# A change to a kernel

A Trainium2 kernel in raw Bass. Each change is traced through the code before it is run; then its result is given, and at the end why.

## The inputs

From the reference program:

~~~python
D_MODEL = 1024
BATCH = 1
SEQ = 1024
DEPTH = 2
N_MIXERS = 3
EPS = 1e-6
D_FF = 4 * D_MODEL
MLSTM_HEADS = 4
MLSTM_DV = D_MODEL // MLSTM_HEADS
MLSTM_DQK = MLSTM_DV // 2
MLSTM_CHUNK = 128
GATE_SOFTCAP = 15.0
MLSTM_QK = MLSTM_HEADS * MLSTM_DQK
MLSTM_IN = 2 * MLSTM_QK + 2 * D_MODEL + 2 * MLSTM_HEADS
DIFF_HEADS = 8
DIFF_DH = D_MODEL // (2 * DIFF_HEADS)
DIFF_DV = 2 * DIFF_DH
Q_BLOCK = 128
ROPE_THETA = 10000.0
SSD_INNER = 2 * D_MODEL
SSD_HEADDIM = 64
SSD_HEADS = SSD_INNER // SSD_HEADDIM
SSD_GROUPS = 8
SSD_STATE = 128
SSD_CONV = 4
SSD_CHUNK = 128
SSD_BC = SSD_GROUPS * SSD_STATE
SSD_CONV_DIM = SSD_INNER + 2 * SSD_BC
SSD_IN = SSD_INNER + SSD_CONV_DIM + SSD_HEADS
kernel_name = 'hybrid_mlstm_diffattn_ssd_trunk'
~~~

The reference program's inputs, by name, type and shape:

~~~text
x: float32 [1, 1024, 1024]
ln_mix: float32 [2, 1024]
ln_mlp: float32 [2, 1024]
w_up: float32 [2, 1024, 4096]
w_down: float32 [2, 4096, 1024]
ln_f: float32 [1024]
mlstm_w_in: float32 [1, 1024, 3080]
mlstm_b_gate: float32 [1, 8]
mlstm_norm: float32 [1, 1024]
mlstm_w_out: float32 [1, 1024, 1024]
diff_w_in: float32 [1, 1024, 3072]
diff_lam: float32 [1, 4, 64]
diff_norm: float32 [1, 128]
diff_w_out: float32 [1, 1024, 1024]
ssd_w_in: float32 [0, 1024, 6176]
ssd_conv_w: float32 [0, 4, 4096]
ssd_conv_b: float32 [0, 4096]
ssd_dt_bias: float32 [0, 32]
ssd_A_log: float32 [0, 32]
ssd_D: float32 [0, 32]
ssd_norm: float32 [0, 2048]
ssd_w_out: float32 [0, 2048, 1024]
~~~

## The kernel

This version passes the check below. Parts that the changes do not touch are left out, as marked.

~~~python
import math
import concourse.bass as bass
from concourse import mybir
from contextlib import ExitStack
import numpy as np
D = 1024
S = 1024
P = 128
NT = D // P
HALF = S // 2
NB = S // P
DFF = 4 * D
MH = 4
MV = D // MH
MQ = MV // 2
AH = 8
EPS = 1e-6
CAP = 15.0
NEG = -1e30
# ... lines 20 to 25 stand in the diff
    inv = (np.float32(10000.0) ** (-np.arange(0, dh, 2, dtype=np.float32) / np.float32(dh))).astype(np.float32)
    ang = np.arange(S, dtype=np.float32)[None, :] * inv[:, None]
    c, s = np.cos(ang), np.sin(ang)
    return (np.concatenate([c, c, c, c], 0).astype(np.float32),
            np.concatenate([-s, s, -s, s], 0).astype(np.float32))
class Chain:
    def __init__(self, engine, sem):
        self.engine, self.sem, self.base, self.n = engine, sem, 0, 0
    def link(self, ins):
        ins.then_inc(self.sem, 1)
        self.n += 1
        self.engine.wait_ge(self.sem, self.base + self.n)
    def turn(self, start, index, per):
        self.base, self.n = start + index * per, 0
    def straight(self, start):
        self.base, self.n = start, 0
class Feed:
    def __init__(self, do, total):
        self.do, self.total, self.at = do, total, 0
    def __call__(self, n):
        end = min(self.at + n, self.total)
        self.do(self.at, end)
# ... lines 48 to 54 stand in the diff
    G_MIX = [1, 1 + 24 + 8 + 64]
    G_OUT = [g + 24 for g in G_MIX]
    G_MLP = [g + 8 for g in G_OUT]
    HID_OUT = [0, 80]
    HID_MLP = [16, 96]
    hspill = nc.dram_tensor("hspill", [P, NT, S], f32, kind="Internal").ap()
    with ExitStack() as ctx:
        def sem(name):
            return ctx.enter_context(nc.semaphore(name))
        def sb(name, shape, dt=f32, stack=ctx):
            return stack.enter_context(nc.sbuf_tensor(name, shape, dt))
        h = sb("h", [P, NT, S])
        rstd_bc = sb("rstd_bc", [P, 2, HALF])
        acc = sb("acc", [P, 2, HALF])
        relu = sb("relu", [P, 2, HALF])
        sq = sb("sq", [P, 2, HALF])
# ... lines 71 to 74 left out
        gain = sb("gain", [P, 5, NT])
# ... lines 76 to 78 left out
        small = sb("small", [P, 12, NB])
        rstd = sb("rstd", [P, NB])
# ... lines 81 to 87 stand in the diff
        w_lo = sb("w_lo", [P, 2, NT, P], f32r)
        with ExitStack() as s:
            fin = sb("fin", [P, NT, S], stack=s)
            fout = sb("fout", [P, NT, D], stack=s)
        act_hi = sb("act_hi", [P, NT, S], f32r)
        act_lo = sb("act_lo", [P, NT, S], f32r)
        with ExitStack() as s:
            x_tok = sb("x_tok", [P, NB, D], stack=s)
        with ExitStack() as s:
            m_next = sb("m_next", [P, 4, S], stack=s)
            m_cur = sb("m_cur", [P, 4, S], stack=s)
            mo = sb("mo", [P, 2, S], stack=s)
# ... lines 100 to 103 left out
            cb = sb("cb", [P, 8, P], stack=s)
        with ExitStack() as s:
            a_next = sb("a_next", [P, 3, S], stack=s)
            swap = sb("swap", [P, S], stack=s)
# ... lines 108 to 115 stand in the diff
            at = sb("at", [P, NB, P], stack=s)
        hid_hi = sb("hid_hi", [P, NT, S], f32r)
        hid_lo = sb("hid_lo", [P, NT, S], f32r)
# ... lines 119 to 132 left out
        o8 = sq[:, :, :].rearrange("p a b -> p (a b)").rearrange("p (n d) -> p n d", d=P)
        dps = ctx.enter_context(nc.psum_tensor("dps", [P, 2, HALF], f32))
        aps = ctx.enter_context(nc.psum_tensor("aps", [P, 4, HALF], f32))
# ... lines 136 to 142 stand in the diff
        half_done = sem("half_done")
        evac = sem("evac")
        act_ready = sem("act_ready")
        emit_hi = sem("emit_hi")
# ... lines 147 to 154 stand in the diff
        lam_sums, lam_exp = sem("lam_sums"), sem("lam_exp")
        gate_act, gate_dve = sem("gate_act"), sem("gate_dve")
        gt_done, gates_ready = sem("gt_done"), sem("gates_ready")
        rowsel_ready, rb_done, nm_ready = sem("rowsel_ready"), sem("rb_done"), sem("nm_ready")
# ... lines 159 to 165 stand in the diff
        vt_done, vt_ready = sem("vt_done"), sem("vt_ready")
# ... lines 167 to 173 stand in the diff
        @block.sync
        def _(sp):
            def load_panel(g, slot, src):
                sp.wait_ge(w_split, g - 1)
                sp.dma_start(w_raw[:, slot], src).then_inc(w_ld[slot], 16)
# ... lines 179 to 186 stand in the diff
            for j in range(2):
                sp.dma_start(w_raw[:, 0, :, 32 * j:32 * j + MH],
                             m_w[:, gcol0 + MH * j:gcol0 + MH * (j + 1)]
                             .rearrange("(t p) n -> p t n", p=P)).then_inc(gate_ld, 16)
            def mixer_loads(layer):
                def six(i, first=False):
                    g = G_MIX[layer] + 6 * i
                    for p in range(6):
                        if layer == 0:
                            w = m_w
                            base, step = [(1024, 256), (1152, 256), (512, 128), (0, 128),
# ... lines 198 to 204 left out
                        slot = (G_MIX[layer] + p) % 2
                        if first and layer == 0 and p == 0:
                            sp.dma_start(w_raw[:, slot], tiles(w, col)).then_inc(w_ld[slot], 16)
                        else:
                            load_panel(g + p, slot, tiles(w, col))
                        if first and p == 1:
                            sp.wait_ge(act_ready, 32 * layer + 16)
                            sp.dma_start(hspill, h[:, :, :]).then_inc(spilled, 16)
                six(0, True)
                with sp.Fori(1, 4) as i:
                    six(i)
                w = (m_w_out if layer == 0 else a_w_out)[0]
                for p in range(2):
# ... lines 218 to 224 stand in the diff
                        load_panel(G_OUT[layer] + 2 * i + p, (G_OUT[layer] + p) % 2,
                                   tiles(w, i * (2 * P) + p * P))
            def mlp_loads(layer):
                g0 = G_MLP[layer]
# ... lines 229 to 243 left out
            for n in range(NB):
                sp.wait_ge(f_out, 2 * n + 2)
                sp.dma_start(out_v[:, n], fout[:, n]).then_inc(out_st, 16)
            sp.wait_ge(out_st, 16 * NB)
# ... lines 248 to 253 stand in the diff
            nc.gpsimd.memset(ones[:, :], 1.0).then_inc(pool_chain, 1)
            pool.wait_ge(pool_chain, 4)
            nc.gpsimd.affine_select(out=ident[:, :], in_=ident[:, :], compare_op=ALU.not_equal,
                                    fill=1.0, base=0, pattern=[[-1, P]],
# ... lines 258 to 264 left out
            def split(g, slot, use, first=False):
                if not first:
                    pool.wait_ge(w_ld[slot], 16 * use)
                    pool.wait_ge(half_done, 2 * (g - 1))
                nc.gpsimd.tensor_tensor(w_hi[:, slot], w_raw[:, slot],
                                        ones[:, :].unsqueeze(1).broadcast_to([P, NT, P]),
                                        ALU.mult).then_inc(pool_chain, 1)
                pool.wait_ge(pool_chain, 5 + g)
                nc.gpsimd.tensor_tensor(w_lo[:, slot], w_raw[:, slot], w_hi[:, slot].bitcast(f32),
                                        ALU.subtract).then_inc(w_split, 1)
            pool.wait_ge(gate_ld, 32)
# ... lines 276 to 295 stand in the diff
                    last = nc.tensor.matmul(dps[:, half], w_hi[:, slot, k], rl, start=False,
                                            stop=(k == NT - 1))
                    if hook and k == 3:
                        hook()
                last.then_inc(half_done, 1)
            def dense(g0, slot0, start, end):
                for u in range(start, end):
                    p, half, k = u // 16, (u // 8) % 2, u % 8
                    g, slot = g0 + p, (slot0 + p) % 2
# ... lines 305 to 309 left out
                    nc.tensor.matmul(dps[:, half], w_hi[:, slot, k], rh, start=(k == 0), stop=False)
                    nc.tensor.matmul(dps[:, half], w_lo[:, slot, k], rh, start=False, stop=False)
                    last = nc.tensor.matmul(dps[:, half], w_hi[:, slot, k], rl, start=False, stop=(k == NT - 1))
                    if k == NT - 1:
# ... lines 314 to 319 stand in the diff
                last.then_inc(ss_done, 1)
            def broadcast_rstd(e):
                pe.wait_ge(rstd_ready, e + 1)
# ... lines 323 to 327 left out
            def first_panel(g, e, first=False):
                half_panel(g, g % 2, 0, act_hi, act_lo, act_ready, 16 * e, first=first)
# ... lines 330 to 340 stand in the diff
                A, H = (act_hi, act_lo), (hid_hi, hid_lo)
                first_panel(g0, e)
                panels(g0, s0, 2, *A, skip=1)
# ... lines 344 to 350 left out
                with pe.Fori(0, 3) as c:
                    down(c)
                    with pe.Fori(0, 4) as i:
                        panels(g0 + 16 * (c + 1) + 2 * i, s0, 2, *A)
# ... lines 355 to 361 stand in the diff
            for d in range(NT):
# ... lines 363 to 371 stand in the diff
            first_panel(G_GATE, 0, first=True)
            def gate_transposes():
# ... lines 374 to 378 left out
            def mlstm_core(hd, feed):
# ... lines 380 to 416 left out
                pe.wait_ge(hy_ready, hd + 1)
# ... lines 418 to 431 left out
            def attention_core(hd, a, feed):
                if a:
                    pe.wait_ge(oy_out, 2 * hd)
                pe.wait_ge(evac, 2 * (G_MIX[1] + 3 * hd + 3))
                for n in range(NB):
                    last = nc.tensor.transpose(mps[:, n // 4, (n % 4) * P:(n % 4 + 1) * P],
                                               a_next[:, 2, n * P:(n + 1) * P], ident[:, :])
# ... lines 439 to 444 stand in the diff
                        w = max(P * (m + 1), 2 * P)
                        for c in range(2):
                            if m >= 1:
                                pe.wait_ge(exp_done, 2 * (n - 1) + c + 1)
                            rows_ = slice(m * P, (m + 1) * P)
# ... lines 450 to 458 stand in the diff
                        m, n = s - 1, 8 * hd + s - 1
                        pe.wait_ge(comb_ready, n + 1)
# ... lines 461 to 479 left out
                pe.wait_ge(on_ready, hd + 1)
# ... lines 481 to 486 left out
            def two_heads(i, last=False):
                for a in range(2):
                    more = 0 if last and a else 3 * 16
                    g, slot = G_MIX[1] + 6 * i + 3 * (a + 1), (G_MIX[1] + 3 * (a + 1)) % 2
# ... lines 491 to 508 left out
        def _(act):
            for e, src in enumerate([ln_mix[0], ln_mlp[0], ln_mix[1], ln_mlp[1], ln_f]):
                act.dma_start(gain[:, e], src.rearrange("(t p) -> p t", p=P), allow_slow_non_contiguous=True).then_inc(const_ld, 16)
# ... lines 512 to 514 left out
            for j in range(2):
                act.dma_start(gbias[32 * j:32 * j + MH, 0:1],
                              m_b[0, MH * j:MH * (j + 1)].rearrange("(p t) -> p t", t=1)).then_inc(const_ld, 16)
            act.dma_start(lam[:, :, :], a_lam[0].partition_broadcast(P)).then_inc(const_ld, 16)
            act.wait_ge(const_ld, 16 * 10)
# ... lines 520 to 546 stand in the diff
                for d in range(NT):
                    for half in range(2):
                        emit(e, d, half, 16 * e + 2 * d + half,
                             evac, 2 * (g + d) + half + 1)
            def mlp(layer):
                g0 = G_MLP[layer]
                def up(c, f, u):
                    for half in range(2):
                        n = 64 * layer + 16 * c + 2 * f + half
                        act.wait_ge(evac, 2 * (g0 + 16 * c + f) + half + 1)
                        act.wait_ge(hid_ready, HID_MLP[layer] + 16 * c + 2 * f + half - 1)
# ... lines 558 to 564 stand in the diff
                            up(c, 2 * i + p, p)
                emissions(2 * layer + 2, g0 + 56)
            act.wait_ge(lam_sums, 1)
            nc.scalar.activation(lamc[:, 0:2], lamc[:, 2:4], ACT.Exp).then_inc(lam_exp, 1)
# ... lines 569 to 575 stand in the diff
                                         bias=gbias[32:32 + MH, 1:2]))
            ch.link(nc.scalar.activation(g_ex, g_tf, ACT.Exp, scale=-CAP))
            nc.scalar.activation(g_nlf, g_ex, ACT.Ln, bias=1.0)
            nc.scalar.activation(g_li, g_ti, ACT.Copy, scale=CAP).then_inc(gate_act, 1)
            act.wait_ge(gate_dve, 1)
            nc.scalar.activation(g_out[32:32 + MH], g_afloor, ACT.Exp)
            nc.scalar.activation(g_out[64:64 + MH], g_akey, ACT.Exp)
# ... lines 583 to 589 stand in the diff
                nc.scalar.activation(mo[:, :, :], mo[:, :, :], ACT.Sigmoid).then_inc(sig_ready, 1)
                act.wait_ge(nm_ready, hd + 1)
                for s in range(NB + 1):
                    if s < NB:
# ... lines 594 to 598 left out
                        nc.scalar.activation(vt[:, b, 0:MV], aps[:, b, P:3 * P], ACT.Copy).then_inc(v_ready, 1)
# ... lines 600 to 603 left out
                    if s >= 1:
                        c, n, b = s - 1, 8 * hd + s - 1, (s - 1) % 2
                        act.wait_ge(n_done, n + 1)
# ... lines 607 to 625 stand in the diff
                    for q, r in enumerate([32, 0, 96, 64]):
                        act.dma_start(to[32 * q:32 * q + 32], a_next[r:r + 32, j]).then_inc(swapped[j], 16)
                act.wait_ge(vt_done, hd + 1)
                for j in range(2):
                    last = nc.scalar.activation(vtok[:, 4 * j:4 * j + 4],
                                                mps[:, j].rearrange("p (n d) -> p n d", d=P), ACT.Copy)
# ... lines 632 to 641 stand in the diff
                        for t in range(BATCHES[m]):
                            u = BEFORE[m] + t
# ... lines 644 to 647 left out
                            nc.scalar.activation(at[:, 3 * t:3 * t + k],
                                                 mps[:, u % 2, 0:k * P].rearrange("p (n d) -> p n d", d=P),
                                                 ACT.Copy).then_inc(t_out, 1)
                    if s < NB:
                        m, n = s, 8 * hd + s
                        w = P * (m + 1)
                        for c in range(2):
# ... lines 655 to 657 left out
                            nc.scalar.activation(ee[:, c, 0:w], flat(aps[:, 2 * c:2 * c + 2])[:, 0:w],
                                                 ACT.Exp, bias=small[:, 7 + c, m:m + 1],
                                                 accum_out=small[:, 9 + c, m:m + 1]).then_inc(exp_done, 1)
                    if s >= 1:
# ... lines 662 to 664 left out
                        nc.scalar.activation(o8[:, m], mps[:, 0, 3 * P:4 * P], ACT.Copy,
                                             scale=small[:, 11, m:m + 1])
# ... lines 667 to 689 stand in the diff
                                    AX.X, ALU.add).then_inc(lam_sums, 1)
            nc.vector.tensor_scalar(gbias[0:4, 1:2], gbias[0:4, 0:1], 1.0 / CAP, None, ALU.mult)
            nc.vector.tensor_scalar(gbias[32:36, 1:2], gbias[32:36, 0:1], 1.0 / CAP, None, ALU.mult)
            ch.link(nc.vector.tensor_scalar(again[:, 1:2], again[:, 0:1], 1.0 - LAM_INIT, None, ALU.mult))
            dve.wait_ge(lam_exp, 1)
            ch.link(nc.vector.tensor_tensor(lamc[:, 2:3], lamc[:, 1:2], lamc[:, 0:1], ALU.subtract))
            ch.link(nc.vector.tensor_scalar(lamc[:, 0:1], lamc[:, 2:3], -LAM_INIT, None, ALU.add))
            dve.wait_ge(const_ok, 4)
# ... lines 698 to 703 stand in the diff
                else:
# ... lines 705 to 721 stand in the diff
                    ch.link(nc.vector.tensor_copy(rstd_bc[:, 1], aps[:, 1]))
            def take(g, half, dst, scale=1.0):
                dve.wait_ge(half_done, 2 * g + half + 1)
                nc.vector.scalar_tensor_tensor(dst, dps[:, half], scale, rstd_bc[:, half], ALU.mult,
                                               ALU.mult).then_inc(evac, 1)
            def add_h(g, d, half):
                cut = slice(half * HALF, (half + 1) * HALF)
                dve.wait_ge(half_done, 2 * g + half + 1)
                nc.vector.tensor_tensor(h[:, d, cut], h[:, d, cut], dps[:, half:half + 1] if
# ... lines 731 to 739 stand in the diff
                                                hid_hi[:, t, cut].bitcast(f32),
                                                ALU.subtract).then_inc(hid_ready, 1)
            def out_product(layer):
                nc.vector.memset(acc[:, :, :], 0.0)
                for d in range(NT):
                    dve.wait_ge(reloaded, 16 * (8 * layer + NT))
# ... lines 746 to 748 left out
            def mlp(layer):
                g0 = G_MLP[layer]
                def up(c, f):
                    for half in range(2):
                        g = g0 + 16 * c + f
                        cut = slice(half * HALF, (half + 1) * HALF)
                        dve.wait_ge(half_done, 2 * g + half + 1)
                        nc.vector.scalar_tensor_tensor(relu[:, half], dps[:, half], 0.0, rstd_bc[:, half],
                                                       ALU.max, ALU.mult).then_inc(evac, 1)
                        dve.wait_ge(sq_ready, 64 * layer + 16 * c + 2 * f + half + 1)
                        nc.vector.tensor_tensor(hid_lo[:, ds(f, 1), cut], sq[:, half:half + 1],
                                                hid_hi[:, ds(f, 1), cut].bitcast(f32),
                                                ALU.subtract).then_inc(hid_ready, 1)
# ... lines 762 to 779 left out
            for d in range(NT):
                dve.wait_ge(xt_done, d + 1)
                for half in range(2):
                    nc.vector.tensor_copy(h[:, d, half * HALF:(half + 1) * HALF],
                                          aps[:, 2 * (d % 2) + half]).then_inc(xt_copied, 1)
# ... lines 785 to 790 stand in the diff
                                        rstd_bc[0:32 + MH, half], ALU.mult).then_inc(evac, 1)
            nc.vector.memset(g_out, 0.0)
# ... lines 793 to 798 stand in the diff
                last = nc.vector.tensor_tensor_scan(out=g_nb[:, chunk[c]], data0=g_nlf[:, chunk[c]],
                                                    data1=g_nlf[:, chunk[c]], initial=0.0,
                                                    op0=ALU.add, op1=ALU.max)
# ... lines 802 to 808 stand in the diff
                end = slice((c + 1) * P - 1, (c + 1) * P)
                ch.link(nc.vector.tensor_tensor(mst[:, c + 1:c + 2], g_m[:, end], g_nb[:, end], ALU.subtract))
                nc.vector.tensor_scalar(g_astate[:, chunk[c]], g_m[:, chunk[c]], mst[:, c:c + 1], None,
                                        ALU.subtract)
# ... lines 813 to 826 stand in the diff
                                             [:, :, 32 * q:32 * q + MH])
            ch.link(last)
            nc.vector.memset(small[:, 0, 0:1], 0.0).then_inc(gates_ready, 1)
            def mlstm_core(hd, feed):
                dve.wait_ge(evac, 2 * (G_MIX[0] + 6 * hd + 4))
                nc.vector.tensor_scalar(flat(rowsel[:, :, :]), rows, ident[:, ds(hd, 1)], None,
                                        ALU.mult).then_inc(rowsel_ready, 1)
                nc.vector.tensor_scalar(selrow, rows, ident[:, ds(hd + 32, 1)], None,
                                        ALU.mult).then_inc(rowsel_ready, 1)
# ... lines 836 to 848 left out
                for s in range(NB + 1):
                    if s < NB:
# ... lines 851 to 856 left out
                        nc.vector.tensor_tensor(pm[:, b], em[:, b], aps[:, b, 3 * P:4 * P],
                                                ALU.mult).then_inc(p_ready, 1)
                        feed(3)
                    if s >= 1:
                        c, n, b = s - 1, 8 * hd + s - 1, (s - 1) % 2
                        dve.wait_ge(n_done, n + 1)
                        nc.vector.scalar_tensor_tensor(st[:, 1 - b], st[:, b],
                                                       sc[:, c // 4, (c % 4 + 1) * P - 1:(c % 4 + 1) * P],
                                                       mps[:, 0, 0:MV + 1], ALU.mult,
                                                       ALU.add).then_inc(st_ready, 1)
                        feed(2 if s < NB else 6)
                dve.wait_ge(num_out, 8 * hd + 8)
                den = hn[:, :, MV]
                ch.link(nc.vector.scalar_tensor_tensor(small[:, 7], den, -1.0, den, ALU.mult, ALU.max))
                ch.link(nc.vector.tensor_tensor(small[:, 7], small[:, 7],
                                                cols[:, 1, :, ds(hd, 1)].rearrange("p a b -> p (a b)"), ALU.max))
# ... lines 873 to 882 stand in the diff
                                        ALU.mult).then_inc(hy_ready, 1)
# ... lines 884 to 886 left out
                for j in range(2):
                    for half in range(2):
                        cut = slice(half * HALF, (half + 1) * HALF)
                        nc.vector.scalar_tensor_tensor(h[:, ds(2 * hd + j, 1), cut].rearrange("p a b -> p (a b)"),
# ... lines 891 to 897 stand in the diff
                ch.turn(start, hd, PER_HEAD)
                feed = Feed(lambda u, v: mlstm_takes(hd + 1, u, v), 6 * 16)
                mlstm_core(hd, feed)
                assert ch.n == PER_HEAD
# ... lines 902 to 914 left out
            def attention_core(hd, feed):
                dve.wait_ge(evac, 2 * (G_MIX[1] + 3 * hd + 2))
                for j, (to, partner) in enumerate([(rot[:, :], swap[:, :]), (ee[:, 0], ee[:, 1])]):
                    nc.vector.tensor_tensor(to, a_next[:, j], cosb[:, :], ALU.mult)
                    dve.wait_ge(swapped[j], 64 * hd + 64)
# ... lines 920 to 933 stand in the diff
                        w = P * (m + 1)
# ... lines 935 to 943 left out
                        ch.link(nc.vector.tensor_scalar(small[:, 1, m:m + 1], small[:, 0, m:m + 1],
                                                        small[:, 9, m:m + 1], lamc[:, 0:1], ALU.mult, ALU.mult))
                        nc.vector.scalar_tensor_tensor(ee[:, 0, 0:w], ee[:, 1, 0:w], small[:, 1, m:m + 1],
                                                       ee[:, 0, 0:w], ALU.mult, ALU.add).then_inc(comb_ready, 1)
# ... lines 948 to 957 stand in the diff
                dve.wait_ge(spilled, 32)
                for half in range(2):
                    nc.vector.tensor_scalar(flat(h[:, ds(hd, 1), half * HALF:(half + 1) * HALF]),
# ... lines 961 to 967 stand in the diff
                feed = Feed(lambda u, v: attention_takes(hd + 1, u, v), 3 * 16)
                attention_core(hd, feed)
                assert ch.n == PER_HEAD
# ... lines 971 to 977 left out
            dve.wait_ge(rstd_ready, 5)
            for n in range(NB):
                for j in range(2):
                    dve.wait_ge(ft_done, 2 * n + j + 1)
                    nc.vector.tensor_scalar(fout[:, n, j * HALF:(j + 1) * HALF], aps[:, 2 * (n % 2) + j],
                                            rstd[:, n:n + 1], None, ALU.mult).then_inc(f_out, 1)
# ... lines 984 to 998 left out
~~~

## The check

Each version is built for the chip and then run in the instruction-level simulator with its race detector on. The run must end, and the outputs must be finite and agree with the reference within bounds. A version can fail by a data race, a semaphore race, a deadlock, NaN or inf, wrong values, a read of memory that it has not written, or a refusal by the build. The simulator fills memory that was never written with NaN and refuses most reads of bytes that still belong to an earlier tile.

## Change 1, to the kernel above

~~~diff
--- before.py
+++ after.py
@@ -20,6 +20,8 @@
 BATCHES = [-(-(m + 1) // 3) for m in range(NB)]
 BEFORE = [sum(BATCHES[:m]) for m in range(NB)]
 BATCH = sum(BATCHES)
+RSQRT_LINKS = 9
+MAP = [slice(0, 64), slice(64, 128)]
 LAM_INIT = 0.8 - 0.6 * math.exp(-0.3 * 1)
 def rope_constants():
     dh = D // (2 * AH)
@@ -48,7 +50,7 @@
         self.at = end
 def trunk(nc, x, ln_mix, ln_mlp, w_up, w_down, ln_f, m_w_in, m_b, m_norm, m_w_out,
           a_w_in, a_lam, a_norm, a_w_out, cos_t, sin_t, out):
-    f32, f32r = mybir.dt.float32, mybir.dt.float32r
+    f32, f32r, i32 = mybir.dt.float32, mybir.dt.float32r, mybir.dt.int32
     ALU, ACT, AX = mybir.AluOpType, mybir.ActivationFunctionType, mybir.AxisListType
     ds = bass.ds
     G_GATE = 0
@@ -81,7 +83,6 @@
         cols = sb("cols", [P, 3, NB, MH])
         lam = sb("lam", [P, 4, 64])
         lamc = sb("lamc", [P, 4])
-        mapm = sb("mapm", [P, 2])
         mst = sb("mst", [MH, NB + 1])
         w_raw = sb("w_raw", [P, 2, NT, P])
         w_hi = sb("w_hi", [P, 2, NT, P], f32r)
@@ -108,8 +109,7 @@
             rot = sb("rot", [P, S], stack=s)
             q_hi = sb("q_hi", [P, 2, S], f32r, stack=s)
             q_lo = sb("q_lo", [P, 2, S], f32r, stack=s)
-            k_hi = sb("k_hi", [P, S], f32r, stack=s)
-            k_lo = sb("k_lo", [P, S], f32r, stack=s)
+            k_st = sb("k_st", [P, 2, S], f32r, stack=s)
             cosb = sb("cosb", [P, S], stack=s)
             sinb = sb("sinb", [P, S], stack=s)
             ee = sb("ee", [P, 2, S], stack=s)
@@ -136,7 +136,7 @@
         mps = ctx.enter_context(nc.psum_tensor("mps", [P, 2, HALF], f32))
         const_ld, cs_ld = sem("const_ld"), sem("cs_ld")
         gate_ld = sem("gate_ld")
-        x_ld = sem("x_ld")
+        x_ld = [sem(f"x_ld{j}") for j in range(4)]
         w_ld = [sem("w_ld0"), sem("w_ld1")]
         w_split = sem("w_split")
         const_ok = sem("const_ok")
@@ -147,8 +147,8 @@
         hid_ready = sem("hid_ready")
         sq_ready = sem("sq_ready")
         ysplit = sem("ysplit")
-        xt_done, xt_copied = sem("xt_done"), sem("xt_copied")
-        ss_done, ms_ready, rs_ready = sem("ss_done"), sem("ms_ready"), sem("rs_ready")
+        xt_done, xt_copied, x_added = sem("xt_done"), sem("xt_copied"), sem("x_added")
+        ss_done = sem("ss_done")
         rstd_ready, bc_done = sem("rstd_ready"), sem("bc_done")
         spilled, reloaded = sem("spilled"), sem("reloaded")
         dve_chain, act_chain, pool_chain = sem("dve_chain"), sem("act_chain"), sem("pool_chain")
@@ -159,7 +159,7 @@
         sig_ready = sem("sig_ready")
         a_done, v_ready, e_ready, p_ready = sem("a_done"), sem("v_ready"), sem("e_ready"), sem("p_ready")
         n_done, st_ready, num_out = sem("n_done"), sem("st_ready"), sem("num_out")
-        hms_ready, hrs_ready, hy_ready = sem("hms_ready"), sem("hrs_ready"), sem("hy_ready")
+        hy_ready = sem("hy_ready")
         hy_done, y_out = sem("hy_done"), sem("y_out")
         swapped = [sem("q_swapped"), sem("k_swapped")]
         rot_ready, qk_hi, qk_ready = sem("rot_ready"), sem("qk_hi"), sem("qk_ready")
@@ -167,7 +167,7 @@
         s_done, max_ready, exp_done = sem("s_done"), sem("max_ready"), sem("exp_done")
         comb_ready, t_done, t_out = sem("comb_ready"), sem("t_done"), sem("t_out")
         pv_done, o_out = sem("pv_done"), sem("o_out")
-        oms_ready, ors_ready, on_ready = sem("oms_ready"), sem("ors_ready"), sem("on_ready")
+        on_ready = sem("on_ready")
         oy_done, oy_out = sem("oy_done"), sem("oy_out")
         ft_done, f_out, out_st = sem("ft_done"), sem("f_out"), sem("out_st")
         block = ctx.enter_context(nc.Block())
@@ -179,8 +179,9 @@
             def tiles(w, col):
                 return w[:, ds(col, P)].rearrange("(t p) n -> p t n", p=P)
             x_v = x[0].rearrange("(n p) d -> p n d", p=P)
-            for n in range(NB):
-                sp.dma_start(x_tok[:, n], x_v[:, n]).then_inc(x_ld, 16)
+            for d in range(NT):
+                sp.dma_start(x_tok[:, :, d * P:(d + 1) * P],
+                             x_v[:, :, d * P:(d + 1) * P]).then_inc(x_ld[d % 4], 16)
             gcol0 = 2 * MH * MQ + 2 * D
             m_w, a_w = m_w_in[0], a_w_in[0]
             sp.wait_ge(const_ok, 1)
@@ -218,7 +219,7 @@
                     g = G_OUT[layer] + p
                     load_panel(g, g % 2, tiles(w, p * P))
                 for t in range(NT):
-                    sp.wait_ge(hid_ready, HID_OUT[layer] + 2 * t + 2)
+                    sp.wait_ge(hid_ready, HID_OUT[layer] + NT + t + 1)
                     sp.dma_start(h[:, t], hspill[:, t]).then_inc(reloaded, 16)
                 with sp.Fori(1, 4) as i:
                     for p in range(2):
@@ -248,6 +249,7 @@
         @block.gpsimd
         def _(pool):
             nc.gpsimd.memset(w_raw[:, 0], 0.0).then_inc(const_ok, 1)
+            nc.gpsimd.memset(acc[:, :, :], 0.0)
             nc.gpsimd.memset(ident[:, :], 0.0).then_inc(pool_chain, 1)
             nc.gpsimd.memset(mask_sl[:, :], 0.0).then_inc(pool_chain, 1)
             nc.gpsimd.memset(mask_qk[:, :], 0.0).then_inc(pool_chain, 1)
@@ -276,20 +278,25 @@
             split(0, 0, 0, first=True)
             pool.wait_ge(w_ld[1], 16)
             split(1, 1, 0, first=True)
+            for n in range(2 * NT):
+                pool.wait_ge(emit_hi, n + 1)
+                if n >= 2:
+                    pool.wait_ge(x_added, n - 1)
+                nc.gpsimd.tensor_tensor(acc[:, n % 2], acc[:, n % 2], sq[:, n % 2], ALU.add).then_inc(x_added, 1)
             split(2, 0, 1)
             with pool.Fori(0, (G_MLP[1] + 64 - 3) // 2) as i:
                 split(3 + 2 * i, 1, i + 2)
                 split(4 + 2 * i, 0, i + 2)
         @block.tensor
         def _(pe):
-            def half_panel(g, slot, half, hi, lo, ready=None, base=0, hook=None, first=False):
+            def half_panel(g, slot, half, hi, lo, ready=None, base=0, hook=None, first=False, by_half=False):
                 if half == 0:
                     pe.wait_ge(w_split, g + 1)
                 if not first:
                     pe.wait_ge(evac, 2 * g + half - 1)
                 for k in range(NT):
                     if ready is not None:
-                        pe.wait_ge(ready, base + 2 * k + half + 1)
+                        pe.wait_ge(ready, base + (NT * half + k if by_half else 2 * k + half) + 1)
                     rh, rl = hi[:, k, half * HALF:(half + 1) * HALF], lo[:, k, half * HALF:(half + 1) * HALF]
                     nc.tensor.matmul(dps[:, half], w_hi[:, slot, k], rh, start=(k == 0), stop=False)
                     nc.tensor.matmul(dps[:, half], w_lo[:, slot, k], rh, start=False, stop=False)
@@ -314,6 +321,8 @@
                         last.then_inc(half_done, 1)
             def sum_squares(e):
                 pe.wait_ge(act_ready, 16 * (e + 1))
+                if e == 0:
+                    pe.wait_ge(x_added, 16)
                 for j in range(NB):
                     last = nc.tensor.matmul(mps[:, 0, j:j + 1], acc[:, j // 4, (j % 4) * P:(j % 4 + 1) * P],
                                             ones[:, 0:1], start=True, stop=True)
@@ -330,11 +339,11 @@
                 sum_squares(e)
                 half_panel(g, g % 2, 1, act_hi, act_lo, act_ready, 16 * e,
                            hook=lambda: broadcast_rstd(e), first=first)
-            def panels(g, slot0, n, hi, lo, ready=None, base=0, skip=0):
+            def panels(g, slot0, n, hi, lo, ready=None, base=0, skip=0, by_half=False):
                 for p in range(skip, n):
                     for half in range(2):
                         half_panel(g + p, (slot0 + p) % 2, half, hi, lo,
-                                   ready if p == 0 else None, base)
+                                   ready if p == 0 else None, base, by_half=by_half)
             def mlp(layer):
                 g0, e = G_MLP[layer], 2 * layer + 1
                 s0 = g0 % 2
@@ -355,7 +364,7 @@
                 down(3)
             def out_product(layer):
                 g = G_OUT[layer]
-                panels(g, g % 2, 2, hid_hi, hid_lo, ready=hid_ready, base=HID_OUT[layer])
+                panels(g, g % 2, 2, hid_hi, hid_lo, ready=hid_ready, base=HID_OUT[layer], by_half=True)
                 with pe.Fori(1, 4) as i:
                     panels(g + 2 * i, g % 2, 2, hid_hi, hid_lo)
             pe.wait_ge(const_ok, 4)
@@ -363,9 +372,8 @@
                 b = 2 * (d % 2)
                 if d >= 2:
                     pe.wait_ge(xt_copied, 2 * (d - 1))
+                pe.wait_ge(x_ld[d % 4], 16 * (d // 4 + 1))
                 for n in range(NB):
-                    if d == 0:
-                        pe.wait_ge(x_ld, 16 * NB)
                     last = nc.tensor.transpose(aps[:, b + n // 4, (n % 4) * P:(n % 4 + 1) * P],
                                                x_tok[:, n, d * P:(d + 1) * P], ident[:, :])
                 last.then_inc(xt_done, 1)
@@ -439,6 +447,7 @@
                 last.then_inc(vt_done, 1)
                 feed(16)
                 pe.wait_ge(qk_ready, hd + 1)
+                pe.wait_ge(qk_hi, 6 * hd + 6)
                 for s in range(NB + 1):
                     if s < NB:
                         m, n = s, 8 * hd + s
@@ -450,9 +459,8 @@
                             for o in range(0, w, HALF):
                                 e = max(min(w, o + HALF), o + 2 * P)
                                 to = aps[:, 2 * c + o // HALF, 0:e - o]
-                                nc.tensor.matmul(to, q_hi[:, c, rows_], k_hi[:, o:e], start=True, stop=False)
-                                nc.tensor.matmul(to, q_lo[:, c, rows_], k_hi[:, o:e], start=False, stop=False)
-                                last = nc.tensor.matmul(to, q_hi[:, c, rows_], k_lo[:, o:e],
+                                nc.tensor.matmul(to, q_hi[:, c, rows_], k_st[:, c, o:e], start=True, stop=False)
+                                last = nc.tensor.matmul(to, q_lo[:, c, rows_], k_st[:, c, o:e],
                                                         start=False, stop=True)
                             last.then_inc(s_done, 1)
                     if s >= 1:
@@ -520,27 +528,21 @@
             def emit(e, d, half, n, ready, value):
                 cut = slice(half * HALF, (half + 1) * HALF)
                 act.wait_ge(ready, value)
-                if not isinstance(n, int) or n >= 2:
-                    act.wait_ge(act_ready, n - 1)
+                if n >= 2:
+                    act.wait_ge(x_added if e == 0 else act_ready, n - 1)
                 src = h[:, d, cut]
                 nc.scalar.activation(sq[:, half], src, ACT.Square)
                 to = fin if e == 4 else act_hi
                 nc.scalar.activation(to[:, d, cut], src, ACT.Copy,
                                      scale=gain[:, e, d:d + 1]).then_inc(emit_hi, 1)
-            def rsqrt(ready, value, ms, ln, out_, done, chain):
-                act.wait_ge(ready, value)
-                chain.link(nc.scalar.activation(ln, ms, ACT.Ln))
-                nc.scalar.activation(out_, ln, ACT.Exp, scale=-0.5).then_inc(done, 1)
             ch = Chain(act, act_chain)
-            def norm(e):
-                rsqrt(ms_ready, e + 1, small[:, 0], small[:, 1], small[:, 2], rs_ready, ch)
             def split_y(layer):
                 if layer == 0:
                     act.wait_ge(y_out, 4 * MH)
                 else:
                     act.wait_ge(oy_out, 2 * AH)
-                for t in range(NT):
-                    for half in range(2):
+                for half in range(2):
+                    for t in range(NT):
                         cut = slice(half * HALF, (half + 1) * HALF)
                         nc.scalar.activation(hid_hi[:, t, cut], h[:, t, cut], ACT.Copy).then_inc(ysplit, 1)
             def emissions(e, g):
@@ -558,7 +560,6 @@
                         cut = slice(half * HALF, (half + 1) * HALF)
                         nc.scalar.activation(hid_hi[:, ds(f, 1), cut], relu[:, half:half + 1], ACT.Square)
                         nc.scalar.activation(sq[:, half], relu[:, half], ACT.Square).then_inc(sq_ready, 1)
-                norm(2 * layer + 1)
                 with act.Fori(0, 4) as c:
                     with act.Fori(0, 4) as i:
                         for p in range(2):
@@ -569,7 +570,6 @@
             for d in range(NT):
                 for half in range(2):
                     emit(0, d, half, 2 * d + half, xt_copied, 2 * d + half + 1)
-            norm(0)
             act.wait_ge(evac, 2)
             ch.link(nc.scalar.activation(g_ti, g_z[0:MH], ACT.Tanh, scale=1.0 / CAP, bias=gbias[0:MH, 1:2]))
             ch.link(nc.scalar.activation(g_tf, g_z[32:32 + MH], ACT.Tanh, scale=1.0 / CAP,
@@ -583,7 +583,6 @@
             nc.scalar.activation(rows[32:32 + MH], g_astate, ACT.Exp, scale=-1.0)
             nc.scalar.activation(rows[0:MH], g_m, ACT.Copy, scale=-1.0).then_inc(gate_act, 1)
             act.wait_ge(gates_ready, 1)
-            MCH = ch.n
             def mlstm_core(hd):
                 g = G_MIX[0] + 6 * hd
                 act.wait_ge(evac, 2 * (g + 6))
@@ -607,19 +606,14 @@
                         nc.scalar.activation(hn[:, c], aps[:, 2 + b, 0:MV + 1], ACT.Copy)
                         nc.scalar.activation(mps[:, 1, b * MV:(b + 1) * MV], aps[:, 2 + b, 0:MV], ACT.Square,
                                              accum_out=small[:, 3, c:c + 1]).then_inc(num_out, 1)
-                rsqrt(hms_ready, hd + 1, small[:, 4], small[:, 5], small[:, 6], hrs_ready, ch)
             with act.Fori(0, MH) as hd:
-                ch.turn(MCH, hd, 1)
                 mlstm_core(hd)
-            ch.straight(MCH + MH)
             split_y(0)
             emissions(1, G_OUT[0])
             mlp(0)
             act.wait_ge(half_done, 2 * G_MIX[1])
             act.dma_start(cosb[:, :], cos_t).then_inc(cs_ld, 16)
             act.dma_start(sinb[:, :], sin_t).then_inc(cs_ld, 16)
-            norm(2)
-            ACH = ch.base + ch.n
             def attention_core(hd):
                 for j, to in enumerate([swap[:, :], ee[:, 1]]):
                     act.wait_ge(evac, 2 * (G_MIX[1] + 3 * hd + j + 1))
@@ -632,10 +626,12 @@
                 last.then_inc(vt_ready, 1)
                 act.wait_ge(rot_ready, 2 * hd + 1)
                 for c in range(2):
-                    last = nc.scalar.activation(q_hi[:, c], rot[:, :], ACT.Copy, scale=mapm[:, c:c + 1])
-                last.then_inc(qk_hi, 1)
+                    nc.scalar.activation(q_hi[MAP[c], c], rot[MAP[c], :], ACT.Copy).then_inc(qk_hi, 1)
                 act.wait_ge(rot_ready, 2 * hd + 2)
-                nc.scalar.activation(k_hi[:, :], ee[:, 0], ACT.Copy).then_inc(qk_hi, 1)
+                for c in range(2):
+                    nc.scalar.activation(k_st[MAP[c], c], ee[MAP[c], 0], ACT.Copy).then_inc(qk_hi, 1)
+                for c in range(2):
+                    nc.scalar.activation(q_hi[MAP[1 - c], c], rot[MAP[c], :], ACT.Copy).then_inc(qk_hi, 1)
                 for s in range(NB + 1):
                     if s >= 1:
                         m, n = s - 1, 8 * hd + s - 1
@@ -667,23 +663,15 @@
                         nc.scalar.activation(acc[:, b, 0:P], mps[:, 0, 3 * P:4 * P], ACT.Square,
                                              scale=small[:, 11, m:m + 1],
                                              accum_out=small[:, 3, m:m + 1]).then_inc(o_out, 1)
-                rsqrt(oms_ready, hd + 1, small[:, 4], small[:, 5], small[:, 6], ors_ready, ch)
             with act.Fori(0, AH) as hd:
-                ch.turn(ACH, hd, 1)
                 attention_core(hd)
-            ch.straight(ACH + AH)
             split_y(1)
             emissions(3, G_OUT[1])
             mlp(1)
-            norm(4)
         @block.vector
         def _(dve):
             dve.wait_ge(const_ld, 16 * 10)
             ch = Chain(dve, dve_chain)
-            nc.vector.memset(acc[:, :, :], 0.0)
-            for c in range(2):
-                nc.vector.memset(mapm[64 * c:64 * c + 64, c:c + 1], 1.0)
-                nc.vector.memset(mapm[64 - 64 * c:128 - 64 * c, c:c + 1], 0.0)
             ch.link(nc.vector.tensor_tensor(relu[:, 0, 0:64], lam[:, 0], lam[:, 1], ALU.mult))
             ch.link(nc.vector.tensor_tensor(relu[:, 0, 64:128], lam[:, 2], lam[:, 3], ALU.mult))
             nc.vector.tensor_reduce(lamc[:, 2:4], relu[:, 0, 0:128].rearrange("p (a b) -> p a b", a=2),
@@ -698,6 +686,11 @@
             def emit(e, d, half, n):
                 cut = slice(half * HALF, (half + 1) * HALF)
                 dve.wait_ge(emit_hi, n + 1)
+                if e == 0:
+                    nc.vector.scalar_tensor_tensor(act_lo[:, d, cut], h[:, d, cut], gain[:, e, d:d + 1],
+                                                   act_hi[:, d, cut].bitcast(f32), ALU.mult,
+                                                   ALU.subtract).then_inc(act_ready, 1)
+                    return
                 add = nc.vector.tensor_tensor(acc[:, half], acc[:, half], sq[:, half], ALU.add)
                 if e == 4:
                     add.then_inc(act_ready, 1)
@@ -705,17 +698,20 @@
                     nc.vector.scalar_tensor_tensor(act_lo[:, d, cut], h[:, d, cut], gain[:, e, d:d + 1],
                                                    act_hi[:, d, cut].bitcast(f32), ALU.mult,
                                                    ALU.subtract).then_inc(act_ready, 1)
-            def newton(y, xx, out_, t):
-                ch.link(nc.vector.tensor_tensor(t, y, y, ALU.mult))
-                ch.link(nc.vector.tensor_tensor(t, t, xx, ALU.mult))
-                ch.link(nc.vector.tensor_scalar(t, t, -0.5, 1.5, ALU.mult, ALU.add))
-                return nc.vector.tensor_tensor(out_, y, t, ALU.mult)
+            def rsqrt(v, y, t):
+                ch.link(nc.vector.tensor_scalar(y.bitcast(i32), v.bitcast(i32), -0.5, float(0x5F3759DF),
+                                                ALU.mult, ALU.add))
+                for step in range(3):
+                    ch.link(nc.vector.tensor_tensor(t, y, y, ALU.mult))
+                    ch.link(nc.vector.scalar_tensor_tensor(t, t, -0.5, v, ALU.mult, ALU.mult))
+                    last = nc.vector.scalar_tensor_tensor(y, t, 1.5, y, ALU.add, ALU.mult)
+                    if step < 2:
+                        ch.link(last)
+                return last
             def norm(e):
                 dve.wait_ge(ss_done, e + 1)
-                nc.vector.tensor_scalar(small[:, 0], mps[:, 0, 0:NB], 1.0 / D, EPS, ALU.mult,
-                                        ALU.add).then_inc(ms_ready, 1)
-                dve.wait_ge(rs_ready, e + 1)
-                newton(small[:, 2], small[:, 0], rstd[:, :], small[:, 1]).then_inc(rstd_ready, 1)
+                ch.link(nc.vector.tensor_scalar(small[:, 0], mps[:, 0, 0:NB], 1.0 / D, EPS, ALU.mult, ALU.add))
+                rsqrt(small[:, 0], rstd[:, :], small[:, 1]).then_inc(rstd_ready, 1)
                 if e < 4:
                     dve.wait_ge(bc_done, e + 1)
                     nc.vector.tensor_copy(rstd_bc[:, 0], aps[:, 0])
@@ -731,9 +727,9 @@
                                         isinstance(d, bass.DynSlice) else dps[:, half],
                                         ALU.add).then_inc(evac, 1)
             def split_y(layer):
-                for t in range(NT):
-                    for half in range(2):
-                        n = 2 * t + half
+                for half in range(2):
+                    for t in range(NT):
+                        n = NT * half + t
                         cut = slice(half * HALF, (half + 1) * HALF)
                         dve.wait_ge(ysplit, 16 * layer + n + 1)
                         nc.vector.tensor_tensor(hid_lo[:, t, cut], h[:, t, cut],
@@ -785,6 +781,13 @@
                 for half in range(2):
                     emit(0, d, half, 2 * d + half)
             norm(0)
+            def mlstm_takes(hd, start, end):
+                dsts = [(m_next[:, 0], 1.0), (m_next[:, 1], 1.0), (m_next[:, 2], 1.0),
+                        (m_next[:, 3], MQ ** -0.5), (mo[:, 0], 1.0), (mo[:, 1], 1.0)]
+                for u in range(start, end):
+                    if u % 8 == 7:
+                        (dst, scale), half = dsts[u // 16], (u // 8) % 2
+                        take(G_MIX[0] + 6 * hd + u // 16, half, dst[:, half * HALF:(half + 1) * HALF], scale)
             for half in range(2):
                 dve.wait_ge(half_done, half + 1)
                 nc.vector.tensor_tensor(g_z[0:32 + MH, half * HALF:(half + 1) * HALF], dps[0:32 + MH, half],
@@ -793,6 +796,7 @@
             nc.vector.memset(rows, 0.0)
             nc.vector.memset(vt[:, :, MV:MV + 1], 1.0)
             nc.vector.memset(mst[:, 0:1], 0.0)
+            mlstm_takes(0, 0, 16)
             dve.wait_ge(gate_act, 1)
             chunk = [slice(c * P, (c + 1) * P) for c in range(NB)]
             for c in range(NB):
@@ -802,7 +806,10 @@
             ch.link(last)
             g_g = g_out[0:MH]
             ch.link(nc.vector.tensor_tensor(g_g, g_li, g_nb, ALU.add))
+            mlstm_takes(0, 16, 24)
             for c in range(NB):
+                if c in (3, 6):
+                    mlstm_takes(0, 8 * (c // 3 + 2), 8 * (c // 3 + 3))
                 ch.link(nc.vector.tensor_tensor_scan(out=g_m[:, chunk[c]], data0=g_g[:, chunk[c]],
                                                      data1=g_g[:, chunk[c]], initial=mst[:, c:c + 1],
                                                      op0=ALU.max, op1=ALU.max))
@@ -813,14 +820,7 @@
                 nc.vector.tensor_scalar(g_akey[:, chunk[c]], g_g[:, chunk[c]], g_m[:, end], None,
                                         ALU.subtract)
             nc.vector.tensor_tensor(g_afloor, g_nb, g_m, ALU.subtract).then_inc(gate_dve, 1)
-            def mlstm_takes(hd, start, end):
-                dsts = [(m_next[:, 0], 1.0), (m_next[:, 1], 1.0), (m_next[:, 2], 1.0),
-                        (m_next[:, 3], MQ ** -0.5), (mo[:, 0], 1.0), (mo[:, 1], 1.0)]
-                for u in range(start, end):
-                    if u % 8 == 7:
-                        (dst, scale), half = dsts[u // 16], (u // 8) % 2
-                        take(G_MIX[0] + 6 * hd + u // 16, half, dst[:, half * HALF:(half + 1) * HALF], scale)
-            mlstm_takes(0, 0, 6 * 16)
+            mlstm_takes(0, 5 * 8, 6 * 16)
             dve.wait_ge(gt_done, 1)
             for q in range(3):
                 last = nc.vector.tensor_copy(cols[:, q], aps[:, 0:2].rearrange("p a (c r) -> p (a c) r", r=P)
@@ -873,10 +873,8 @@
                 ch.link(nc.vector.reciprocal(small[:, 8], small[:, 7]))
                 ch.link(nc.vector.tensor_tensor(small[:, 9], small[:, 8], small[:, 8], ALU.mult))
                 ch.link(nc.vector.tensor_tensor(small[:, 9], small[:, 9], small[:, 3], ALU.mult))
-                nc.vector.tensor_scalar(small[:, 4], small[:, 9], 1.0 / MV, EPS, ALU.mult,
-                                        ALU.add).then_inc(hms_ready, 1)
-                dve.wait_ge(hrs_ready, hd + 1)
-                ch.link(newton(small[:, 6], small[:, 4], small[:, 10], small[:, 5]))
+                ch.link(nc.vector.tensor_scalar(small[:, 4], small[:, 9], 1.0 / MV, EPS, ALU.mult, ALU.add))
+                ch.link(rsqrt(small[:, 4], small[:, 10], small[:, 5]))
                 ch.link(nc.vector.tensor_tensor(small[:, 10], small[:, 10], small[:, 8], ALU.mult))
                 nc.vector.tensor_tensor(hn[:, :, 0:MV], hn[:, :, 0:MV],
                                         small[:, 10].unsqueeze(2).broadcast_to([P, NB, MV]),
@@ -891,7 +889,7 @@
                                                        aps[:, 2 * j + half], mgain[:, ds(2 * hd + j, 1)],
                                                        mo[:, j, cut], ALU.mult, ALU.mult).then_inc(y_out, 1)
                 dve.wait_ge(y_out, 4 * hd + 4)
-            PER_HEAD = 11
+            PER_HEAD = 9 + RSQRT_LINKS
             dve.wait_ge(gate_act, 2)
             start = ch.base + ch.n
             with dve.Fori(0, MH - 1) as hd:
@@ -920,14 +918,17 @@
                     ch.link(nc.vector.tensor_tensor(partner, partner, sinb[:, :], ALU.mult))
                     nc.vector.tensor_tensor(to, to, partner, ALU.add).then_inc(rot_ready, 1)
                 feed(8)
-                dve.wait_ge(qk_hi, 2 * hd + 1)
                 for c in range(2):
-                    nc.vector.scalar_tensor_tensor(q_lo[:, c], rot[:, :], mapm[:, c:c + 1],
-                                                   q_hi[:, c].bitcast(f32), ALU.mult, ALU.subtract)
-                dve.wait_ge(qk_hi, 2 * hd + 2)
-                nc.vector.tensor_tensor(k_lo[:, :], ee[:, 0], k_hi[:, :].bitcast(f32),
-                                        ALU.subtract).then_inc(qk_ready, 1)
+                    dve.wait_ge(qk_hi, 6 * hd + c + 1)
+                    for to in (MAP[c], MAP[1 - c]):
+                        nc.vector.tensor_tensor(q_lo[to, c], rot[MAP[c], :], q_hi[MAP[c], c].bitcast(f32),
+                                                ALU.subtract)
                 feed(8)
+                for c in range(2):
+                    dve.wait_ge(qk_hi, 6 * hd + c + 3)
+                    last = nc.vector.tensor_tensor(k_st[MAP[1 - c], c], ee[MAP[c], 0],
+                                                   k_st[MAP[c], c].bitcast(f32), ALU.subtract)
+                last.then_inc(qk_ready, 1)
                 for s in range(NB + 1):
                     if s < NB:
                         m, n = s, 8 * hd + s
@@ -948,10 +949,9 @@
                     if s >= 1:
                         feed(3 if s < NB else 10)
                 dve.wait_ge(o_out, 8 * hd + 8)
-                nc.vector.tensor_scalar(small[:, 4], small[:, 3], 1.0 / (D // AH), EPS, ALU.mult,
-                                        ALU.add).then_inc(oms_ready, 1)
-                dve.wait_ge(ors_ready, hd + 1)
-                ch.link(newton(small[:, 6], small[:, 4], small[:, 2], small[:, 5]))
+                ch.link(nc.vector.tensor_scalar(small[:, 4], small[:, 3], 1.0 / (D // AH), EPS, ALU.mult,
+                                                ALU.add))
+                ch.link(rsqrt(small[:, 4], small[:, 2], small[:, 5]))
                 nc.vector.tensor_tensor(o8, o8, small[:, 2].unsqueeze(2).broadcast_to([P, NB, P]),
                                         ALU.mult).then_inc(on_ready, 1)
                 dve.wait_ge(oy_done, hd + 1)
@@ -961,7 +961,7 @@
                                             mps[:, half], again[:, 1:2], None, ALU.mult).then_inc(oy_out, 1)
             dve.wait_ge(cs_ld, 32)
             attention_takes(0, 0, 3 * 16)
-            PER_HEAD = 2 + 4 * NB + 4
+            PER_HEAD = 4 + 4 * NB + RSQRT_LINKS
             start = ch.base + ch.n
             with dve.Fori(0, AH - 1) as hd:
                 ch.turn(start, hd, PER_HEAD)
~~~

### Trace

1. Inventory, in the diff's order.
 - `RSQRT_LINKS = 9` and `MAP` halves are added, with `i32`; `mapm` is removed; `k_hi`/`k_lo` become `k_st[P,2,S]`, the same bytes.
 - `x_ld` becomes four semaphores. `x_added` is new; `ms_ready`, `rs_ready` and the head equivalents go.
 - SP loads `x_tok` by eight column blocks; the reload waits on `HID_OUT + NT + t + 1`.
 - Pool clears `acc` and adds `sq` into it for e = 0.
 - PE: `by_half`, an `x_added` wait, `x_ld[d % 4]` waits, two score matmuls in place of three, a `qk_hi` wait.
 - ACT: the rsqrt parts are removed, `split_y` is half-major, q and k copies go by half.
 - DVE: integer-seeded `rsqrt`, early `mlstm_takes`, new q/k remainders, new `PER_HEAD`.

2. `x_added`. Does `acc` or `sq` get overwritten early? Pool memsets `acc` ahead of the memsets counted by `pool.wait_ge(pool_chain, 4)`. At n = 0 it waits `emit_hi` 1; at n = 2 it waits `x_added` 1, so n = 0 is complete; at n = 15 it waits 14. ACT at n = 2 waits `x_added` 1 before rewriting `sq[:,0]`; at n = 15 it waits 14, which is n = 13 complete. PE waits `x_added` 16 before reading `acc`. DVE no longer writes `acc` at e = 0, and its later writes follow `ss_done`. Closed.

3. Does placing the Pool loop before `split(2, 0, 1)` block PE? Panels 0 and 1 need `w_split` 1 and 2, both issued before the loop. The loop needs only ACT emissions, fed by `xt_copied`. No cycle is seen.

4. Input loads. The new lines are `for d in range(NT): sp.dma_start(x_tok[:, :, d * P:(d + 1) * P], ...).then_inc(x_ld[d % 4], 16)`, with no SP wait inside the loop. All eight DMAs are issued in succession. Semaphore `x_ld[0]` receives 16 from block 0 and 16 from block 4; `x_ld[1]` from blocks 1 and 5; likewise to 3 and 7.
 PE executes `pe.wait_ge(x_ld[d % 4], 16 * (d // 4 + 1))`. For d = 0 this is `x_ld[0] >= 16`; d = 3, `x_ld[3] >= 16`; d = 4, `x_ld[0] >= 32`; d = 7, `x_ld[3] >= 32`.
 Is the value 16 at d = 0 owned by block 0 alone? Block 4 may already be in flight. The Trainium skill's page on DMA says up to 16 engines finish independently, each adding 1, that DMAs on one issuing engine do not complete in FIFO order, and that two DMAs in flight on one semaphore can meet a wait before the first has landed. Twelve increments from block 0 and four from block 4 also make 16.

5. Does another line order block 4 behind block 0's wait? SP's first printed wait, `sp.wait_ge(const_ok, 1)`, stands after the loop. No line makes block 4's issue depend on PE having passed d = 0. The second-round waits for 32 are totals and are sound; the four first-round waits are partial. Other shared DMA counters contrast: `const_ld` is awaited at 16 * 10, `gate_ld` at 32, `swapped[j]` at 64 per head, `reloaded` at all eight. `w_ld[slot]` is reused only after `load_panel` waits on `w_split`. The old `x_ld` was awaited at `16 * NB`, also a total. The suspicion stands: the wait at d = 0 can be met by different increments.

6. `by_half`. For half 0, k = 0 the wait is base + 1; half 1, k = 7 gives base + 16. ACT and DVE produce `n = NT * half + t` in that order. Reload of t = 0 waits base + 9, after both halves of row 0; t = 7 waits base + 16. Consistent.

7. DVE `rsqrt`. Is the integer operand legal and are the counts right? The Trainium skill's VectorE page says integer operands are converted to fp32, exact only below 2^24; the rounding touches low bits of a seed, and three Newton steps follow. Links: 1 + 3 + 3 + 2 = 9, the last instruction being returned.
 For mLSTM, the old 11 with newton's 3 plus its outer link leaves 7; the new count is 7 + 1 + 9 + 1 = 18 = 9 + 9. For attention: 2 + 32 + 1 + 9 + 1 = 45 = 4 + 32 + 9. Both asserts hold.

8. Removed ACT waits. Could ACT overwrite `small[:, 3]`, `hn` or `o8` of the next head early? Those writes follow PE products, and PE waits `hy_ready` or `on_ready` for `hd + 1` first; DVE issues those after its last read. Ordered.

9. Attention operands. For c = 0, ACT writes `q_hi[0:64, 0]`, `k_st[0:64, 0]` and `q_hi[64:128, 0]`; DVE writes `q_lo` in both halves and `k_st[64:128, 0]` as the remainder. The two matmuls give (q_hi + q_lo)(k_hi + k_lo). DVE's paired inputs both start at `MAP[c]`, so the cross-quadrant hazard does not arise. ACT raises `qk_hi` six times per head; DVE waits 6hd + 1 to 6hd + 4 and PE 6hd + 6, for head 0 and head 7 (48) alike. Every partition of the new operands is written before PE reads it. `rot` is rewritten only after PE's chain for the head. Closed.

10. The moved feed. DVE takes u = 7 and 15 before raising `qk_ready`; PE issues `feed(16)` before waiting `qk_ready`. The takes need only those units. No cycle.

11. Early mLSTM takes. Calls cover 0–16, 16–24, 24–32 (c = 3), 32–40 (c = 6), 40–96, so each unit is taken once. Whether PE reaches unit 39 before waiting on gate results depends on the call site of `gate_transposes`, which is left out; no finding rests on it.

12. Weighing. The arithmetic and most handshakes close. The remaining fault is certain in structure: two unordered DMAs feed one semaphore that PE tests at half its total, at the very start of the kernel. A detector that checks which increments can meet a wait should report it before any value is compared. The only doubt is whether the simulator treats same-queue DMA completions as ordered, which the skill denies for the chip. The forecast is a semaphore race on `x_ld`.

Verdict before the run: it fails with a semaphore race (chance of passing: 27 in 100).

### Result

The version failed with a semaphore race.

~~~text
SemaphoreRace: PE (I-593) waits for semaphore $103 x_ld0 >= 16, which can be met by SP (I-52) (incremented it to 16) and also by SP (I-56) (incremented it to 32): on hardware the wait may pass after either.
~~~

## Trying a fix

Steps 4 and 5 found this: I-593 is PE's wait on `x_ld0 >= 16` at d = 0, I-52 is the DMA of block 0, I-56 that of block 4. Eight semaphores supply each block its own count, for all four pairs, and keep every load in flight.

~~~diff
--- before.py
+++ after.py
@@ -137,5 +137,5 @@
         const_ld, cs_ld = sem("const_ld"), sem("cs_ld")
         gate_ld = sem("gate_ld")
-        x_ld = [sem(f"x_ld{j}") for j in range(4)]
+        x_ld = [sem(f"x_ld{j}") for j in range(NT)]
         w_ld = [sem("w_ld0"), sem("w_ld1")]
         w_split = sem("w_split")
@@ -182,5 +182,5 @@
             for d in range(NT):
                 sp.dma_start(x_tok[:, :, d * P:(d + 1) * P],
-                             x_v[:, :, d * P:(d + 1) * P]).then_inc(x_ld[d % 4], 16)
+                             x_v[:, :, d * P:(d + 1) * P]).then_inc(x_ld[d], 16)
             gcol0 = 2 * MH * MQ + 2 * D
             m_w, a_w = m_w_in[0], a_w_in[0]
@@ -373,5 +373,5 @@
                 if d >= 2:
                     pe.wait_ge(xt_copied, 2 * (d - 1))
-                pe.wait_ge(x_ld[d % 4], 16 * (d // 4 + 1))
+                pe.wait_ge(x_ld[d], 16)
                 for n in range(NB):
                     last = nc.tensor.transpose(aps[:, b + n // 4, (n % 4) * P:(n % 4 + 1) * P],
~~~

Each `x_ld[d]` now receives one DMA's 16 and is awaited at exactly 16, so no other block can meet the wait. Four more semaphores are taken; the change had removed six and added `x_added`, so running out is unlikely. The main risk is a second fault hidden so far, in the early `mlstm_takes`, the integer seed of `rsqrt` or the half-wise attention operands. The printed counts close, so passing is the likelier outcome. Chance of passing: 77 in 100.

The patched version passed the check.

The run confirms that eight single-DMA semaphores remove the race; it passed in the simulator and was not run on a chip. The patch cures the fault: all eight loads still go out with no SP wait between them. It takes four more semaphores. The forecast's "removed six and added `x_added`" leaves out the three that the change added for `x_ld`, so the patched version holds two more than the kernel before the change. No printed line needs the same repair.

## Why change 1 failed

The deciding rule stands in the Trainium skill's DMA page: while two DMAs on one semaphore may be in flight together, a count short of their total does not say that the first has landed. Before the change one semaphore served all the loads too, but PE waited for the total, `16 * NB`, ahead of its first transpose.

By that rule a chip would be exposed too: engines finish independently, so increments from block 4 can fill the count while part of block 0 is still missing, and PE would transpose `x_tok` bytes that have not landed. Not run on a chip.

The trace in hindsight. Steps 4 and 5 decided it, and both hold: the partial count on `x_ld[0]`, and no printed line ordering block 4 behind PE's wait. Recounted: nine links inside `rsqrt`, `PER_HEAD` 18 and 45, `qk_hi` up to 48, and reload waits from base + 9. Step 12's doubt, whether the checker treats DMAs of one queue as completing in order, is settled for this wait: it does not take the increments of blocks 0 and 4 on `x_ld0` as ordered. Step 11 left the call site of `gate_transposes` open. The patched version keeps the early takes, and its run met no deadlock there.

To carry over. When several DMAs share a semaphore, check each wait below its total. A DMA that the wait does not count is safe if its increments are ordered after the wait, or after the increments that the wait counts; if they are ordered after neither, the wait races.
